# A change to a kernel

A Trainium2 kernel in Tile. Each change is traced through the code before it is run; then its result is given, and at the end why.

## The inputs

From the reference program:

~~~python
D_MODEL = 2048
BATCH = 1
SEQ = 256
DEPTH = 1
NSA_HEADS = 8
NSA_GROUPS = 2
NSA_HPG = NSA_HEADS // NSA_GROUPS
NSA_HD = 128
CMP_LEN = 32
CMP_STRIDE = 16
CMP_HID = 256
SLC_LEN = 64
SLC_TOPK = 16
WINDOW = 512
Q_BLOCK = 128
ML_HEADS = 4
ML_DQK = 128
ML_DV = 256
ML_CHUNK = 64
ML_CONV = 4
D_FF = 5632
FFN_CONV = 3
ALPHA = (2 * DEPTH) ** 0.25
BETA = (8 * DEPTH) ** -0.25
LN_EPS = 1e-5
NEG_INF = -1e30
IN_SIZES = (NSA_HEADS * NSA_HD, 3 * 2 * NSA_GROUPS * NSA_HD, 3 * NSA_HEADS,
            2 * ML_HEADS * ML_DQK, ML_HEADS * ML_DV, 2 * ML_HEADS, ML_HEADS * ML_DV, 2 * D_MODEL)
IN_COLS = (NSA_HEADS * NSA_HD + 3 * 2 * NSA_GROUPS * NSA_HD + 3 * NSA_HEADS
           + 2 * ML_HEADS * ML_DQK + ML_HEADS * ML_DV + 2 * ML_HEADS + ML_HEADS * ML_DV + 2 * D_MODEL)
kernel_name = "nsa_mlstm_convffn_hybrid"
_drawn_inputs = setup_inputs
def setup_inputs(seed: int = 0) -> dict:
    key = jax.random.key(seed)
    ks = jax.random.split(key, 24)
    def nrm(k, shape, scale):
        return jax.random.normal(k, shape, jnp.float32) * scale
    d = D_MODEL
    ml_qk_w = 2 * ML_HEADS * ML_DQK
    f_bias = jnp.linspace(3.0, 6.0, ML_HEADS)[None, :] + nrm(ks[9], (DEPTH, ML_HEADS), 0.1)
    i_bias = nrm(ks[10], (DEPTH, ML_HEADS), 0.1)
    return {
        "x": nrm(ks[0], (BATCH, SEQ, d), 1.0),
        "c": nrm(ks[1], (BATCH, d), 1.0),
        "w_ada": nrm(ks[2], (DEPTH, d, 6 * d), d ** -0.5),
        "b_ada": nrm(ks[3], (DEPTH, 6 * d), 0.01),
        "w_in": nrm(ks[4], (DEPTH, d, IN_COLS), d ** -0.5),
        "cmp_pe": nrm(ks[5], (DEPTH, 2, CMP_LEN, NSA_HD), 0.02),
        "cmp_w1": nrm(ks[6], (DEPTH, 2, CMP_LEN * NSA_HD, CMP_HID), (CMP_LEN * NSA_HD) ** -0.5),
        "cmp_w2": nrm(ks[7], (DEPTH, 2, CMP_HID, NSA_HD), CMP_HID ** -0.5),
        "ml_conv_w": nrm(ks[8], (DEPTH, ML_CONV, ml_qk_w), ML_CONV ** -0.5),
        "ml_conv_b": nrm(ks[11], (DEPTH, ml_qk_w), 0.01),
        "ml_gate_b": jnp.concatenate([i_bias, f_bias], axis=-1),
        "ml_norm_g": 1.0 + nrm(ks[12], (DEPTH, ML_HEADS * ML_DV), 0.02),
        "w_br_nsa": nrm(ks[13], (DEPTH, NSA_HEADS * NSA_HD, d), (NSA_HEADS * NSA_HD) ** -0.5),
        "w_br_ml": nrm(ks[14], (DEPTH, ML_HEADS * ML_DV, d), (ML_HEADS * ML_DV) ** -0.5),
        "w_o": nrm(ks[15], (DEPTH, d, d), BETA * d ** -0.5),
        "w_up": nrm(ks[16], (DEPTH, d, 2 * D_FF), d ** -0.5),
        "ffn_conv_w": nrm(ks[17], (DEPTH, FFN_CONV, D_FF), FFN_CONV ** -0.5),
        "ffn_conv_b": nrm(ks[18], (DEPTH, D_FF), 0.01),
        "w_down": nrm(ks[19], (DEPTH, D_FF, d), BETA * D_FF ** -0.5),
        "ln_g": 1.0 + nrm(ks[20], (DEPTH, 2, d), 0.02),
        "ln_b": nrm(ks[21], (DEPTH, 2, d), 0.01),
    }
def setup_inputs(seed=0):
    import zlib
    import numpy as np
    out = dict(_drawn_inputs(seed))
    spreads = {}
    factors = {'b_ada': 6.782,
     'cmp_pe': 198.59,
     'ml_conv_b': 23.334,
     'ml_norm_g': 92.963,
     'ffn_conv_b': 22.893,
     'ln_b': 3.865}
    for name, (base, spread) in spreads.items():
        noise = np.random.default_rng([zlib.crc32(name.encode()), seed]).standard_normal(out[name].shape)
        drawn = base * np.exp(spread * noise) if base else spread * noise
        out[name] = __import__('jax').numpy.asarray(drawn.astype(out[name].dtype))
    for name, factor in factors.items():
        out[name] = (out[name] * factor).astype(out[name].dtype)
    return out
~~~

## The kernel

This version passes the check below. Parts that the changes do not touch are left out, as marked.

~~~python
from contextlib import ExitStack
import concourse.bass as bass
import concourse.tile as tile
from concourse import mybir
from concourse._compat import with_exitstack
F32 = mybir.dt.float32
F32R = mybir.dt.float32r
AF = mybir.ActivationFunctionType
ALU = mybir.AluOpType
AX = mybir.AxisListType
PSUM = bass.MemoryType.PSUM
P = 128
S = 256
D = 2048
KD = D // P
H, G, HPG, HD = 8, 2, 4, 128
NCMP = 15
CMP_LEN, CMP_STRIDE = 32, 16
MH, MDV = 4, 256
DFF = 5632
KF = DFF // P
ALPHA = 2 ** 0.25
# ... lines 23 to 40 stand in the diff
def build(ctx: ExitStack, tc: tile.TileContext, d, out, dbg=None):
    nc = tc.nc
    dbg = dbg or {}
    def dump(name, ap):
        if name in dbg:
            nc.sync.dma_start(dbg[name], ap)
    p0 = ctx.enter_context(tc.tile_pool(name="p0", bufs=1))
    wp = ctx.enter_context(tc.tile_pool(name="wp", bufs=1))
    psm = ctx.enter_context(tc.tile_pool(name="psm", bufs=4, space=PSUM))
    psa = ctx.enter_context(tc.tile_pool(name="psa", bufs=4, space=PSUM))
    cst = p0.tile([P, C_N], F32, name="cst")
    prm = p0.tile([P, R_N], F32, name="prm")
    nc.sync.dma_start(prm, d["prm"])
    nc.sync.dma_start(cst, d["cst"])
    ident = cst[:, C_ID:C_ID + P]
    upper = cst[:, C_U:C_U + P]
    ones = cst[:, C_ONE:C_ONE + P]
    sel4 = cst[:, C_SEL:C_SEL + 32]
    qsel = cst[:, C_SEL:C_SEL + 1]
    msk = cst[:, C_MASK:C_MASK + P]
    def mm(o, lhsT, rhs, start, stop):
        nc.tensor.matmul(o, lhsT, rhs, start=start, stop=stop)
    def t2(shape, name, dt=F32):
        return p0.tile(shape, dt, name=name, tag="t2", bufs=NT2)
    def bank(pool, name, dt=F32):
        return pool.tile([P, 512], dt, name=name, tag="b")
    def load(src):
        n = src.shape[-1]
        t = wp.tile([P, 1024], F32, name="w", tag="w", bufs=WB[0])
        nc.sync.dma_start(t[:, :n], src)
        return t
# ... lines 72 to 97 left out
    def rstd(var, out_ap, n, nm):
        t = p0.tile([P, 3, 8], F32, name="rs_" + nm, tag="rs", bufs=3)
        v, s, q = t[:, 0, :n], t[:, 1, :n], t[:, 2, :n]
        nc.scalar.activation(s, var, AF.Sqrt, bias=epsc)
        nc.vector.tensor_scalar(v, var, EPS, -0.5, op0=ALU.add, op1=ALU.mult)
        nc.vector.reciprocal(s, s)
        nc.vector.tensor_mul(q, s, s)
        nc.vector.tensor_mul(q, q, v)
        nc.vector.scalar_tensor_tensor(out_ap, q, 1.5, s, op0=ALU.add, op1=ALU.mult)
    cs = p0.tile([P, KD], F32, name="cs")
# ... lines 108 to 180 stand in the diff
            pass
    class Ticker:
        def __init__(self):
            self.q, self.credit = [], 0.0
# ... lines 185 to 191 stand in the diff
                    next(self.q[0])
                except StopIteration:
                    self.q.pop(0)
                    self.credit += 1
        def drain(self):
            while self.q:
                run_all(self.q.pop(0))
            self.credit = 0.0
    tk = Ticker()
    gst = ExitStack()
    pg = gst.enter_context(tc.tile_pool(name="pg", bufs=1))
    hT = p0.tile([P, KD, 2, S], F32R, name="hT", tag="hT")
    nT = pg.tile([P, KD, S], F32, name="nT", tag="u16")
    xt = p0.tile([P, 2, D], F32, name="xt", tag="t16")
# ... lines 206 to 208 left out
    def ln_stats(src, nm):
        st = p0.tile([P, 4, 6], F32, name="st_" + nm, tag="st", bufs=2)
        for c in range(4):
            nc.vector.bn_stats(st[:, c, :], src[:, c * 512:(c + 1) * 512])
        return ln_aggr(st, nm)
    def nmr(mv):
        nc.vector.tensor_scalar(mv[:, 1:2], mv[:, 0:1], mv[:, 2:3], -1.0, op0=ALU.mult, op1=ALU.mult)
    def ln_aggr(st, nm):
        mv = p0.tile([P, 3], F32, name="mv_" + nm, tag="mv", bufs=4)
# ... lines 218 to 228 stand in the diff
        nmr(mvx[t])
    def normalise(c):
        for t in range(2):
            v = xt[:, t, c * 512:(c + 1) * 512]
            nc.scalar.activation(v, v, AF.Identity, bias=mvx[t][:, 1:2], scale=mvx[t][:, 2:3])
    def turn(p):
# ... lines 235 to 247 stand in the diff
            k = 2 * p + i
            if i == 0 and not act:
                nc.vector.tensor_scalar(tmp[:, i, :], src_of(i), modc[:, m_sc, k:k + 1],
                                        modc[:, m_sh, k:k + 1], op0=ALU.mult, op1=ALU.add)
            else:
                nc.scalar.activation(tmp[:, i, :], src_of(i), AF.Identity, bias=modc[:, m_sh, k:k + 1],
                                     scale=modc[:, m_sc, k:k + 1])
        nc.scalar.copy(dst[:, 2 * p:2 * p + 2, 0, :], tmp)
        nc.vector.tensor_sub(dst[:, 2 * p:2 * p + 2, 1, :], tmp, dst[:, 2 * p:2 * p + 2, 0, :])
    gates0 = pg.tile([P, NG0, 512], F32, name="gates0")
    ast = ExitStack()
    pa = ast.enter_context(tc.tile_pool(name="pa", bufs=1))
# ... lines 260 to 265 left out
    accQ = pa.tile([P, H, S], F32, name="accQ")
    accM = pa.tile([P, 8, S], F32, name="accM", tag="m8")
    projA = pa.tile([P, 2, ACOLS], F32, name="projA")
    def conv():
        for b in range(8):
            cw = lambda j: prm[:, R_CW + 4 * b + j:R_CW + 4 * b + j + 1]
            y = t2([P, S], "cvt")
            nc.scalar.activation(y, accM[:, b, :], AF.Identity, bias=prm[:, R_CB + b:R_CB + b + 1],
                                 scale=cw(3))
# ... lines 275 to 279 left out
    kcT = pa.tile([P, 2, 16], F32, name="kcT")
    vcm = pa.tile([16, 2, P], F32, name="vcm")
    def compress():
        gTs = []
        w2t = t2([P, 2, 2, P], "w2t")
# ... lines 285 to 291 stand in the diff
                for g in range(2):
                    nc.vector.tensor_tensor(xe[:, 16 * a:16 * a + 16, g, 0:NCMP],
                                            ch[:, :, g, a:a + NCMP],
                                            pe[:, :, None].to_broadcast([P, 16, NCMP]), op=ALU.add)
            ps = bank(psa, "ps_hid")
            for i in range(8):
                t = load(d["cmp_w1"][kv * 8 + i])
                for l in range(4):
                    mm(ps[32 * l:32 * l + 32, :256],
                       xe[:, 4 * i + l, :, :].rearrange("p g n -> p (g n)"),
                       t[:, l * 256:(l + 1) * 256], i == 0, i == 7)
                yield
            hp = t2([P, 256], "hp")
            nc.vector.tensor_copy(hp, ps[:, :256])
            ps = bank(psa, "ps_hs")
            for ho in range(2):
                mm(ps[:, ho * 32:(ho + 1) * 32], hp[:, ho * P:(ho + 1) * P], sel4, True, True)
            gt = pa.tile([P, 2, 32], F32, name="gT%d" % kv)
            nc.scalar.activation(gt, ps[:, :64].rearrange("p (a b) -> p a b", a=2), AF.Gelu_apprx_tanh)
            gTs.append(gt)
        ps = bank(psa, "ps_kc")
        for ho in range(2):
            mm(ps[:, :32], w2t[:, 0, ho, :], gTs[0][:, ho, :], ho == 0, ho == 1)
        nc.vector.tensor_copy(kcT, ps[:, :32].rearrange("p (a b) -> p a b", a=2))
        ps = bank(psa, "ps_vc")
        for g in range(2):
            for ho in range(2):
                mm(ps[:16, g * P:(g + 1) * P], gTs[1][:, ho, g * 16:(g + 1) * 16], w2t[:, 1, ho, :],
                   ho == 0, ho == 1)
        nc.vector.tensor_copy(vcm, ps[:16, :2 * P].rearrange("p (a b) -> p a b", a=2))
    def dest_b(i):
        if i < 2:
            return accC[:, 2 * i:2 * i + 2, :], None
        if i < 4:
            return KT[:, i - 2].rearrange("p t w k -> p w t k"), "kt"
        if i < 8:
# ... lines 328 to 358 stand in the diff
                for k in range(kn):
                    mm_b(ps[:, (b % 2) * S:(b % 2 + 1) * S], wh, wl, bb * kn + k, hT, k0 + k,
                         k == 0, k == kn - 1)
                if b % 2 == 1:
                    dst, kind = dest_b(b // 2)
                    src = (ps.rearrange("p (w t k) -> p w t k", w=2, t=2) if kind
                           else ps.rearrange("p (a b) -> p a b", a=2))
                    if gi == 0:
                        nc.scalar.copy(dst, src)
# ... lines 368 to 397 stand in the diff
    dump("projA", projA)
    def wide(w, i0, kt, xt, rate, nm):
        r = []
        for b in range(2):
            ps = bank(psm, "ps_" + nm)
            for hf in range(kt):
                wh, wl = load_split(w[i0 + b * kt + hf])
                for k in range(8):
                    mm_c(ps, wh, wl, k, xt[b], hf * 8 + k, hf == 0 and k == 0,
                         hf == kt - 1 and k == 7)
                tk.tick(rate)
            r.append(ps)
        return r
    def narrow(dst, pss):
# ... lines 412 to 418 stand in the diff
                wh, wl = load_split(w[i0 + b * kt + hf])
# ... lines 420 to 500 stand in the diff
        (nc.vector.tensor_copy if nev[0] % NEV == 0 else nc.scalar.copy)(dst, src)
    def nsa_probs(g, t):
        Pt = []
        l8 = pa.tile([P, 4, 2], F32, name="l8", tag="l8", bufs=2)
        nm = pa.tile([P, 4, 2], F32, name="nm", tag="nm", bufs=2)
        mr = maskr[:, None, :]
        for b in range(2 if t == 0 else 4):
# ... lines 508 to 527 left out
            if t == 0:
                for i in range(2):
                    for w in range(2):
                        nc.scalar.activation(pt[:, i, w, :], src[:, i, w, :], AF.Exp,
                                             bias=nm[:, 2 * b + i, w:w + 1], scale=SCALE,
                                             accum_out=l8[:, 2 * b + i, w:w + 1])
            else:
                for w in range(2):
                    nc.scalar.activation(pt[:, :, w, :], src[:, :, w, :], AF.Exp,
                                         bias=nm[:, b, w:w + 1], scale=SCALE,
                                         accum_out=l8[:, b, w:w + 1])
        nc.vector.reciprocal(l8, l8)
        nc.vector.tensor_mul(l8, l8, gview[:, t, g * HPG:(g + 1) * HPG, 1:3])
        for b, pt in enumerate(Pt):
            if t == 0:
                sc = l8[:, 2 * b:2 * b + 2, :, None].to_broadcast([P, 2, 2, P])
            else:
                sc = l8[:, b, None, :, None].to_broadcast([P, 2, 2, P])
            nc.vector.tensor_tensor(pt, pt, sc, op=ALU.mult)
# ... lines 547 to 578 stand in the diff
            mm(ps[:, c0:c0 + cn], ident[0:4, h:h + 1].to_broadcast([4, P]), nT4[:, t0:t0 + cn], True, False)
            mm(ps[:, c0:c0 + P], maskr, identr, False, True)
        W = t2([P, 384], "W%d" % h)
        nc.scalar.activation(W[:, :256], ps[:, :256], AF.Exp, bias=uc[:, 0, h:h + 1])
        nc.scalar.activation(W[:, 256:384], ps[:, 256:384], AF.Exp, bias=uc[:, 1, h:h + 1])
        ps = bank(psa, "ps_S")
# ... lines 585 to 603 left out
    def ml_norm():
        nc.vector.scalar_tensor_tensor(rr, den, -1.0, den, op0=ALU.mult, op1=ALU.max)
        nc.vector.tensor_tensor(rr, rr, em, op=ALU.max)
# ... lines 607 to 615 left out
        for h in range(MH):
            for t in range(2):
                nc.scalar.activation(num[:, h, t, :], num[:, h, t, :], AF.Identity,
                                     bias=vr[:, t, h:h + 1], scale=rs[:, t, h:h + 1])
                nc.vector.tensor_mul(num[:, h, t, :], num[:, h, t, :],
                                     so[:, t, h * MDV:(h + 1) * MDV])
    def ml_out(h):
        ps = bank(psa, "ps_yT")
        for c in range(2):
            for t in range(2):
                nc.tensor.transpose(ps[:, (2 * c + t) * P:(2 * c + t + 1) * P],
                                    num[:, h, t, c * P:(c + 1) * P], ident)
        src = ps.rearrange("p (c s) -> p c s", c=2)
# ... lines 629 to 639 stand in the diff
    fill(1)
    ml_norm()
# ... lines 642 to 662 stand in the diff
        if j < NG0:
            gt = gates0[:, j, :]
        else:
            gt = t2([P, 512], "gt")
            nc.scalar.activation(gt, merge_pair(j, RATES[1]), AF.Sigmoid)
        tmp = t2([P, 512], "mt")
        ps = paired(d["w_br"], j * 2, 1, (y_nsaT, y_mlT), RATES[1], "br")
# ... lines 670 to 675 left out
    lnr = pg.tile([P, 2, D], F32, name="lnr", tag="u16")
    def load_x():
        for t in range(2):
            nc.sync.dma_start(xz[:, t, :], d["x"][t * P:(t + 1) * P, :])
    def load_ln(dst, i):
        nc.sync.dma_start(dst[:, 0, :], d["ln_g"][i:i + 1, :].to_broadcast([P, D]))
        nc.sync.dma_start(dst[:, 1, :], d["ln_b"][i:i + 1, :].to_broadcast([P, D]))
# ... lines 683 to 693 left out
    def proj_rows(xT, kn, w, base, grow, first, st, hold, rate, nm, hooks=()):
# ... lines 695 to 711 left out
        for c in range(2):
# ... lines 713 to 715 left out
            for k0 in range(0, kn, 4):
# ... lines 717 to 729 left out
                for j in range(m):
                    k = k0 + j
                    for t in range(1 if hold and c == 1 else 2):
                        mm_a(pss[t][:, :256], xT, k, t, wh[:, j], wl[:, j], k == 0, k == kn - 1)
            if hold and c == 1:
                residual(pss[0], 0, c0, 256, grow, first, st)
                for k0, m, wh, wl in held:
# ... lines 737 to 748 stand in the diff
                                       op0=ALU.subtract, op1=ALU.mult)
        nc.vector.scalar_tensor_tensor(z, z, mv[:, 2:3], lb[:, c * 512:(c + 1) * 512],
                                       op0=ALU.mult, op1=ALU.add)
# ... lines 752 to 760 stand in the diff
            affine(mv, t, c, lnr[:, 0, :], lnr[:, 1, :])
            nc.vector.bn_stats(st2[:, c, :], xz[:, t, c * 512:(c + 1) * 512])
        m = ln_aggr(st2, "n%d" % t)
        nmr(m)
        mv2.append(m)
    dump("x1", xz)
    h2T = p0.tile([P, KD, 2, S], F32R, name="h2T", tag="hT")
    for c in range(4):
# ... lines 769 to 779 stand in the diff
            for i in range(2):
                for t in range(2):
                    b = 2 * pp + i
                    nc.tensor.transpose(ps[:, (2 * i + t) * P:(2 * i + t + 1) * P],
                                        n2[t][:, b * P:(b + 1) * P], ident)
# ... lines 785 to 788 left out
    pf = ctx.enter_context(tc.tile_pool(name="pf", bufs=1))
    KH = KF // 2
    uTt = pf.tile([P, KH, 2, S], F32R, name="uTt")
    g2 = pf.tile([P, D], F32, name="g2")
    lnr2 = pf.tile([P, 2, D], F32, name="lnr2")
# ... lines 794 to 800 stand in the diff
        for i in (1, 0):
            sh = 2 - i
            nc.vector.scalar_tensor_tensor(av[:, sh:], ag[:, :S - sh], fw(i), av[:, sh:],
                                           op0=ALU.mult, op1=ALU.add)
        nc.scalar.activation(av, av, AF.Silu)
        nc.vector.tensor_mul(av, av, ag[:, S:])
        u = uTt[:, j % KH]
        nc.scalar.copy(u[:, 0, :], av)
# ... lines 809 to 821 stand in the diff
    hold3 = p0.tile([P, KD, 2, 256], F32R, name="hold3", tag="hT")
# ... lines 823 to 829 stand in the diff
            nc.sync.dma_start(out[t * P:(t + 1) * P, c * 512:(c + 1) * 512],
                              xz[:, t, c * 512:(c + 1) * 512])
def _pack_rows(w):
    import numpy as np
    K = w.shape[0]
# ... lines 835 to 850 left out
def pack(inputs):
# ... lines 852 to 862 left out
    for t in range(2):
        ok = (CMP_STRIDE * n[None, :] + CMP_LEN - 1 <= (t * P + i)[:, None]) & (n[None, :] < NCMP)
        c[:, C_CADD + 16 * t:C_CADD + 16 * t + 16] = np.where(ok, 0.0, NEG)
        c[:, C_C01 + 16 * t:C_C01 + 16 * t + 16] = ok
    c[:, C_SEL:C_SEL + 32] = (i % 32)[:, None] == np.arange(32)[None, :]
# ... lines 868 to 874 stand in the diff
    q[:, R_FB:R_FB + KF] = f["ffn_conv_b"][0].reshape(KF, P).T
    q[:, R_PE:R_PE + 64] = f["cmp_pe"][0].transpose(2, 0, 1).reshape(P, 64)
    r["prm"] = q
    r["b_ada"] = f["b_ada"]
    r["ml_norm_g"] = f["ml_norm_g"]
# ... lines 880 to 908 stand in the diff
        ta.append(_pack_a(ac[rows], AW))
    r["w_in_b"] = np.concatenate(tb)
    r["w_in_a"] = np.concatenate(ta)
    mg = np.stack([_pack_b(w[:, 5664:7712], 8), _pack_b(w[:, 7712:], 8)], 1)
    r["w_mg"] = mg.reshape(64, P, 1024)
# ... lines 914 to 920 stand in the diff
    w1 = f["cmp_w1"][0].reshape(2, 8, 4, P, 256)
    r["cmp_w1"] = w1.transpose(0, 1, 3, 2, 4).reshape(16, P, 1024)
    r["cmp_w2"] = f["cmp_w2"][0].reshape(2, 2, P, P).transpose(2, 0, 1, 3).reshape(P, 512)
    return {k: np.ascontiguousarray(v) for k, v in r.items()}
def kernel(**inputs):
# ... lines 926 to 941 left out
~~~

## The check

Each version is built for the chip and then run in the instruction-level simulator with its race detector on. The run must end, and the outputs must be finite and agree with the reference within bounds. A version can fail by a data race, a semaphore race, a deadlock, NaN or inf, wrong values, a read of memory that it has not written, or a refusal by the build. The simulator fills memory that was never written with NaN and refuses most reads of bytes that still belong to an earlier tile. Tile gives a tile its slot at its first write; tiles of one tag take their slots in the order in which the code first writes them, while other ready work may be reordered; a deadlock over slots is found when the kernel is built.

## Change 1, to the kernel above

~~~diff
--- before.py
+++ after.py
@@ -23,18 +23,20 @@
 EPS = 1e-5
 NEG = -1e30
 SCALE = HD ** -0.5
-GROUPS = [[0, 1], [2, 3], [4, 5], [6, 7]]
 NBLK = 24
 NDOWN = 3 * 11 + 2 * 6
 NEV = 100
+GR = (0.85, 0.7)
+UR = 0.5
 NT2 = 5
-RATES = (1.1, 0.7, 0.3, 1)
-WB = (5, 4, 4)
+RATES = (1.0, 0.75, 0.3)
+WB = (6, 4, 4)
 NG0 = 8
-PE_UNITS = (0,)
+FIRST = 14
+F0 = 1
 ACOLS = 2592
 AW = 432
-A_IF, A_V, A_MV, A_MO = 24, 32, 544, 1568
+A_MO, A_G, A_IF, A_V, A_MV = 0, 1024, 1048, 1056, 1568
 C_ID, C_U, C_ONE, C_MASK, C_CADD, C_C01, C_SEL, C_N = 0, 128, 256, 384, 512, 544, 576, 608
 (R_C, R_BADA, R_CW, R_CB, R_FW, R_FB, R_PE, R_N) = (0, 16, 112, 144, 152, 284, 328, 392)
 @with_exitstack
@@ -108,73 +110,47 @@
     nc.scalar.activation(cs, prm[:, R_C:R_C + KD], AF.Silu)
     modc = p0.tile([P, 6, KD], F32, name="modc")
     def ada_partial(u):
-        acc = [p0.tile([P, 512], F32, name="acc%d" % i, tag="acc%d" % i) for i in range(2)]
-        for i in range(8):
-            t = load(d["w_ada"][u * 8 + i])
-            for j in range(2):
-                sc = cs[:, 2 * i + j:2 * i + j + 1]
-                w = t[:, j * 512:(j + 1) * 512]
-                if i == 0:
-                    nc.vector.tensor_scalar(acc[j], w, sc, None, op0=ALU.mult)
-                else:
-                    nc.vector.scalar_tensor_tensor(acc[j], w, sc, acc[j], op0=ALU.mult, op1=ALU.add)
-            if i < 7:
+        acc = p0.tile([P, 1024], F32, name="acc", tag="acc")
+        for k in range(KD):
+            t = load(d["w_ada"][u * KD + k])
+            if k == 0:
+                nc.vector.tensor_scalar(acc, t, cs[:, 0:1], None, op0=ALU.mult)
+            else:
+                nc.vector.scalar_tensor_tensor(acc, t, cs[:, k:k + 1], acc, op0=ALU.mult, op1=ALU.add)
+            if k < KD - 1:
                 yield
         yield acc
-    def ada_pe(u):
-        ps = bank(psa, "ps_adp")
-        ts = []
-        for i in range(8):
-            ts.append(load(d["w_ada"][u * 8 + i]))
-            if i % 2:
-                for q in range(4):
-                    k = 2 * i - 2 + q
-                    mm(ps[32 * q:32 * q + 32, :], cs[:, k:k + 1].to_broadcast([P, 32]),
-                       ts[q // 2][:, (q % 2) * 512:(q % 2 + 1) * 512], k < 4, k >= 12)
-                ts = []
-            if i < 7:
+    def ada_cols(u, m_sh, m_sc, q):
+        for acc in ada_partial(u):
+            if acc is None:
                 yield
-        acc = t2([P, 512], "adp")
-        nc.scalar.copy(acc, ps)
-        yield acc
-    def spread(acc, pe, nm):
-        ps = bank(psa, nm)
-        if pe:
-            mm(ps, qsel.to_broadcast([P, P]), acc, True, True)
-        else:
-            for j in range(2):
-                mm(ps, ones, acc[j], j == 0, j == 1)
-        return ps
-    def ada_cols(u, m_sh, m_sc, p):
-        pe = u in PE_UNITS
-        for r in (ada_pe if pe else ada_partial)(u):
-            if r is None:
-                yield
-        acc = r
-        ps = spread(acc, pe, "ps_ada")
-        junk = t2([P, P], "dg")
-        for b in range(4):
-            k = 2 * p + b % 2
-            m = m_sh if b < 2 else m_sc
-            nc.vector.scalar_tensor_tensor(junk, ps[:, b * P:(b + 1) * P], 1.0, ident, op0=ALU.mult,
-                                           op1=ALU.mult, accum_out=modc[:, m, k:k + 1])
+        ps = bank(psa, "ps_ada")
+        raw = p0.tile([P, 2, 4], F32, name="raw", tag="raw", bufs=2)
+        for i in range(2):
+            mm(ps[32 * i:32 * i + 32, :], ones[:, 0:32], acc[:, i * 512:(i + 1) * 512], True, True)
+        row = t2([64, 512], "row")
+        nc.scalar.copy(row, ps[0:64, :])
+        for i in range(2):
+            nc.scalar.dma_start(raw[:, i, :], row[32 * i:32 * i + 1, :].rearrange("o (p i) -> p (o i)", i=4))
+        yield
         for i, m in ((0, m_sh), (1, m_sc)):
-            c0 = m * KD + 2 * p
-            nc.vector.tensor_add(modc[:, m, 2 * p:2 * p + 2], modc[:, m, 2 * p:2 * p + 2],
-                                 prm[:, R_BADA + c0:R_BADA + c0 + 2])
-        nc.vector.tensor_scalar(modc[:, m_sc, 2 * p:2 * p + 2], modc[:, m_sc, 2 * p:2 * p + 2],
+            c0 = m * KD + 4 * q
+            nc.vector.tensor_add(modc[:, m, 4 * q:4 * q + 4], raw[:, i, :],
+                                 prm[:, R_BADA + c0:R_BADA + c0 + 4])
+        nc.vector.tensor_scalar(modc[:, m_sc, 4 * q:4 * q + 4], modc[:, m_sc, 4 * q:4 * q + 4],
                                 1.0, None, op0=ALU.add)
         yield
     def ada_rows(u, dst, col, c):
-        pe = u in PE_UNITS
-        for r in (ada_pe if pe else ada_partial)(u):
-            if r is None:
+        for acc in ada_partial(u):
+            if acc is None:
                 yield
-        acc = r
-        bt = t2([P, 512], "badar")
-        nc.sync.dma_start(bt, d["b_ada"][0:1, col:col + 512].to_broadcast([P, 512]))
-        ps = spread(acc, pe, "ps_adar")
-        nc.vector.tensor_add(dst[:, c * 512:(c + 1) * 512], ps, bt)
+        for i in range(2):
+            c0 = c * 1024 + i * 512
+            bt = t2([P, 512], "badar")
+            nc.sync.dma_start(bt, d["b_ada"][0:1, col + c0:col + c0 + 512].to_broadcast([P, 512]))
+            ps = bank(psa, "ps_adar")
+            mm(ps, ones, acc[:, i * 512:(i + 1) * 512], True, True)
+            nc.vector.tensor_add(dst[:, c0:c0 + 512], ps, bt)
         yield
     def run_all(g):
         for _ in g:
@@ -185,7 +161,7 @@
         def add(self, g, front=False):
             self.q.insert(min(1, len(self.q)) if front else len(self.q), g)
         def tick(self, n):
-            self.credit += n
+            self.credit = self.credit + n if self.q else 0.0
             while self.credit >= 1 and self.q:
                 self.credit -= 1
                 try:
@@ -218,11 +194,9 @@
         nc.vector.bn_aggr(mv[:, 0:2], st)
         rstd(mv[:, 1:2], mv[:, 2:3], 1, nm)
         return mv
-    first = [ada_cols(p, 0, 1, p) for p in GROUPS[0]]
-    for g_ in first[:-1]:
-        run_all(g_)
-    for _ in range(6):
-        next(first[-1])
+    first = ada_cols(0, 0, 1, 0)
+    for _ in range(FIRST):
+        next(first)
     mvx = []
     for t in range(2):
         mvx.append(ln_stats(xt[:, t, :], "x%d" % t))
@@ -235,13 +209,14 @@
         ps = bank(psa, "ps_nT")
         for i in range(2):
             for t in range(2):
-                nc.tensor.transpose(ps[:, (2 * i + t) * P:(2 * i + t + 1) * P],
-                                    xt[:, t, (2 * p + i) * P:(2 * p + i + 1) * P], ident)
+                q, b = divmod(2 * p + i, 4)
+                v = xt[:, t, q * 512:(q + 1) * 512].rearrange("s (c b) -> s b c", b=4)
+                nc.tensor.transpose(ps[:, (2 * i + t) * P:(2 * i + t + 1) * P], v[:, b, :], ident)
         nc.scalar.copy(nT[:, 2 * p:2 * p + 2, :], ps.rearrange("p (a b) -> p a b", a=2))
     normalise(0)
     for p in range(2):
         turn(p)
-    run_all(first[-1])
+    run_all(first)
     def modulate(dst, src_of, m_sh, m_sc, p, act):
         tmp = t2([P, 2, S], "hm")
         for i in range(2):
@@ -285,7 +260,7 @@
         nc.sync.dma_start(w2t, d["cmp_w2"].rearrange("p (a b c) -> p a b c", a=2, b=2))
         for kv in range(2):
             xe = pa.tile([P, 32, 2, 16], F32, name="xe", tag="xe")
-            nc.vector.memset(xe, 0.0)
+            nc.gpsimd.memset(xe, 0.0)
             ch = accC[:, 2 * kv:2 * kv + 2, :].rearrange("p g (n q) -> p q g n", q=16)
             for a in range(2):
                 pe = prm[:, R_PE + 32 * kv + 16 * a:R_PE + 32 * kv + 16 * a + 16]
@@ -328,31 +303,103 @@
             return accQ[:, 2 * i - 8:2 * i - 6, :], None
         return accM[:, 2 * i - 16:2 * i - 14, :], None
     tb = ta = 0
-    def ada_mod(p):
-        if p not in GROUPS[0]:
-            yield from ada_cols(p, 0, 1, p)
+    def modulate_in(p):
         modulate(hT, lambda i: nT[:, 2 * p + i, :], 0, 1, p, True)
-        yield
-    for p in GROUPS[0]:
-        run_all(ada_mod(p))
+    def ada_mod(q):
+        yield from ada_cols(q, 0, 1, q)
+        for p in (2 * q, 2 * q + 1):
+            modulate_in(p)
+            yield
+    for p in range(2):
+        modulate_in(p)
     for c in range(1, 4):
         normalise(c)
     for p in range(2, 8):
         turn(p)
-    for gi, prs in enumerate(GROUPS):
-        nxt = GROUPS[gi + 1] if gi + 1 < len(GROUPS) else []
+    gsig = pa.tile([P, 2, 24], F32, name="gsig")
+    gview = gsig.rearrange("p t (h b) -> p t h b", b=3)
+    so = projA[:, :, A_MO:A_MO + 1024]
+    gb = pa.tile([P, 8], F32, name="gb")
+    nc.sync.dma_start(gb, d["ml_gate_b"][0:1, :].to_broadcast([P, 8]))
+    gif = pa.tile([P, 2, 8], F32, name="gif")
+    sm = pa.tile([P, 8, 2, 4], F32, name="sm")
+    lf, mn, fc, uc, mc, em, den, rr = [sm[:, i] for i in range(8)]
+    sc8 = pa.tile([P, 3, 16], F32, name="sc8")
+    cadd = cst[:, C_CADD:C_CADD + 32].rearrange("p (t n) -> p t n", t=2)
+    c01 = cst[:, C_C01:C_C01 + 32].rearrange("p (t n) -> p t n", t=2)
+    def gate_steps(misc):
+        mT, nT4 = misc[0:4, 0, :], misc[0:4, 1, :]
+        Pc = misc[:, 2, :].rearrange("p (t h n) -> p t h n", t=2, h=H)
+        Pf = Pc.rearrange("p t h n -> p (t h) n")
+        nc.scalar.activation(gsig, projA[:, :, A_G:A_G + 24], AF.Sigmoid)
+        nc.scalar.activation(so, so, AF.Sigmoid)
+        nc.vector.tensor_tensor(gif, projA[:, :, A_IF:A_IF + 8], gb[:, None, :].to_broadcast([P, 2, 8]),
+                                op=ALU.add)
+        nc.vector.tensor_scalar(mn, gif[:, :, 4:8], 0.0, None, op0=ALU.min)
+        nc.vector.scalar_tensor_tensor(lf, gif[:, :, 4:8], -1.0, gif[:, :, 4:8], op0=ALU.mult, op1=ALU.min)
+        nc.scalar.activation(lf, lf, AF.Exp)
+        nc.scalar.activation(lf, lf, AF.Ln, bias=1.0)
+        nc.vector.tensor_sub(lf, mn, lf)
+        yield
+        ps = bank(psa, "ps_F")
+        mm(ps[:, 0:4], upper, lf[:, 0, :], True, True)
+        mm(ps[:, 4:8], ones, lf[:, 0, :], True, False)
+        mm(ps[:, 4:8], upper, lf[:, 1, :], False, True)
+        nc.vector.tensor_copy(fc, ps[:, :8].rearrange("p (a b) -> p a b", a=2))
+        nc.vector.tensor_sub(uc, gif[:, :, 0:4], fc)
+        yield
+        ps = bank(psa, "ps_uT")
+        for t in range(2):
+            nc.tensor.transpose(ps[:4, t * P:(t + 1) * P], uc[:, t, :], ident)
+        uT = t2([4, S], "uT")
+        nc.vector.tensor_copy(uT, ps[:4, :S])
+        nc.vector.tensor_tensor_scan(mT, uT, uT, 0.0, op0=ALU.max, op1=ALU.max)
+        yield
+        ps = bank(psa, "ps_mc")
+        for t in range(2):
+            nc.tensor.transpose(ps[:, t * 4:(t + 1) * 4], mT[:, t * P:(t + 1) * P], ident[:4, :4])
+        nc.vector.tensor_add(mc, fc, ps[:, :8].rearrange("p (a b) -> p a b", a=2))
+        nc.scalar.activation(em, mc, AF.Exp, scale=-1.0)
+        nc.vector.tensor_scalar(nT4, mT, -1.0, None, op0=ALU.mult)
+        yield
+        ps = bank(psa, "ps_sc")
+        for t in range(2):
+            for h in range(H):
+                mm(ps[:, (t * H + h) * 16:(t * H + h + 1) * 16], accQ[:, h, t * P:(t + 1) * P],
+                   kcT[:, h // HPG, :], True, True)
+        nc.vector.tensor_tensor(Pc, ps[:, :256].rearrange("p (t h n) -> p t h n", t=2, h=H),
+                                cadd[:, :, None, :].to_broadcast([P, 2, H, 16]), op=ALU.add)
+        nc.vector.tensor_reduce(sc8[:, 0, :], Pf, axis=AX.X, op=ALU.max)
+        nc.vector.tensor_tensor(Pf, Pf, sc8[:, 0, :, None].to_broadcast([P, 16, 16]), op=ALU.subtract)
+        nc.scalar.activation(Pf, Pf, AF.Exp, scale=SCALE)
+        nc.vector.tensor_reduce(sc8[:, 1, :], Pf, axis=AX.X, op=ALU.add)
+        nc.vector.reciprocal(sc8[:, 1, :], sc8[:, 1, :])
+        nc.vector.tensor_mul(sc8[:, 2, :].rearrange("p (t h) -> p t h", t=2),
+                             sc8[:, 1, :].rearrange("p (t h) -> p t h", t=2), gview[:, :, :, 0])
+        nc.vector.tensor_tensor(Pc, Pc, c01[:, :, None, :].to_broadcast([P, 2, H, 16]), op=ALU.mult)
+        nc.vector.tensor_tensor(Pf, Pf, sc8[:, 2, :, None].to_broadcast([P, 16, 16]), op=ALU.mult)
+        ngr = pa.tile([P, 1024], F32, name="ngr", tag="xe")
+        nc.sync.dma_start(ngr, d["ml_norm_g"][0:1, :].to_broadcast([P, 1024]))
+        for t in range(2):
+            nc.vector.tensor_mul(so[:, t, :], so[:, t, :], ngr)
+        yield
+    for gi in range(4):
+        nxt = gi < 3
         if nxt:
-            for p in nxt:
-                tk.add(ada_mod(p))
-        rate = 8.8 * len(nxt) / (12 * len(prs)) if nxt else 0.9
-        kn = 2 * len(prs)
-        k0 = 2 * prs[0]
-        nb = 8 // kn
-        for b0 in range(0, NBLK, nb):
+            tk.add(ada_mod(gi + 1))
+        comp = []
+        def work():
+            if comp and next(comp[0], 1) is None:
+                return
+            comp.clear()
+            tk.tick(GR[0] if nxt else GR[1])
+        kn = 4
+        k0 = 4 * gi
+        for b0 in range(0, NBLK, 2):
             wh, wl = load_split(d["w_in_b"][tb])
             tb += 1
-            tk.tick(rate)
-            for bb in range(nb):
+            work()
+            for bb in range(2):
                 b = b0 + bb
                 if b % 2 == 0:
                     ps = bank(psm, "ps_b")
@@ -368,30 +415,41 @@
                     else:
                         nc.vector.tensor_add(dst, src, dst)
                     if not nxt and b == 3:
-                        tk.add(compress())
-                        for p in range(8):
-                            tk.add(ada_cols(12 + p, 3, 4, p))
+                        comp.append(compress())
+                        for q in range(4):
+                            tk.add(ada_cols(6 + q, 3, 4, q))
                     if not nxt and b == NBLK - 1:
                         conv()
         for c in range(6):
             pss = [bank(psm, "ps_a%d" % t) for t in range(2)]
-            for pi in range(len(prs)):
+            for pi in range(2):
                 wh, wl = load_split(d["w_in_a"][ta])
                 ta += 1
-                tk.tick(rate)
+                work()
                 for i in range(2):
                     k = k0 + 2 * pi + i
                     for t in range(2):
                         mm_a(pss[t][:, :AW], hT, k, t, wh[:, i * AW:(i + 1) * AW],
                              wl[:, i * AW:(i + 1) * AW], k == k0, k == k0 + kn - 1)
+                if not nxt and c > 2:
+                    next(steps, None)
             for t in range(2):
                 dst = projA[:, t, c * AW:(c + 1) * AW]
                 if gi == 0:
                     nc.scalar.copy(dst, pss[t][:, :AW])
                 else:
                     nc.vector.tensor_add(dst, pss[t][:, :AW], dst)
+            if not nxt:
+                if c == 2:
+                    while comp:
+                        work()
+                    misc = pa.tile([P, 4, S], F32, name="misc", tag="c4")
+                    steps = gate_steps(misc)
+                    next(steps)
         if nxt:
             tk.drain()
+    for _ in steps:
+        pass
     dump("hT", hT.bitcast(F32))
     dump("accC", accC)
     dump("accQ", accQ)
@@ -412,7 +470,7 @@
         for b, ps in enumerate(pss):
             nc.scalar.copy(dst[:, b * S:(b + 1) * S], ps[:, S:])
             nc.vector.tensor_add(dst[:, b * S:(b + 1) * S], ps[:, :S], dst[:, b * S:(b + 1) * S])
-    def paired(w, i0, kt, xt, rate, nm):
+    def paired_gen(w, i0, kt, xt, nm):
         ps = bank(psm, "ps_" + nm)
         for b in range(2):
             for hf in range(kt):
@@ -420,81 +478,30 @@
                 for k in range(8):
                     mm_b(ps[:, b * S:(b + 1) * S], wh, wl, k, xt[b], hf * 8 + k, hf == 0 and k == 0,
                          hf == kt - 1 and k == 7)
+                yield
+        yield ps
+    def paired(w, i0, kt, xt, rate, nm):
+        for ps in paired_gen(w, i0, kt, xt, nm):
+            if ps is None:
                 tk.tick(rate)
         return ps
     def merge_pair(j, rate):
         return paired(d["w_mg"], j * 4, 2, (hT, hT), rate, "mg")
-    fill_state = [0]
+    def fill_gen():
+        for j in range(NG0):
+            for ps in paired_gen(d["w_mg"], j * 4, 2, (hT, hT), "mg"):
+                if ps is None:
+                    yield
+            nc.scalar.copy(gates0[:, j, :], ps)
+    filler = fill_gen()
     def fill(n):
         for _ in range(n):
-            j = fill_state[0]
-            if j < NG0:
-                nc.scalar.copy(gates0[:, j, :], merge_pair(j, RATES[0]))
-                fill_state[0] += 1
+            if next(filler, 1) is None:
+                tk.tick(RATES[0])
     y_nsaT = pg.tile([P, H, 2, S], F32R, name="y_nsaT", tag="u16")
     y_mlT = p0.tile([P, 8, 2, S], F32R, name="y_mlT", tag="t16")
-    misc = pa.tile([P, 4, S], F32, name="misc", tag="c4")
-    gsig = pa.tile([P, 2, 24], F32, name="gsig")
-    nc.scalar.activation(gsig, projA[:, :, 0:24], AF.Sigmoid)
-    so = projA[:, :, A_MO:A_MO + 1024]
-    nc.scalar.activation(so, so, AF.Sigmoid)
-    ngr = pa.tile([P, 1024], F32, name="ngr", tag="xe")
-    nc.sync.dma_start(ngr, d["ml_norm_g"][0:1, :].to_broadcast([P, 1024]))
-    for t in range(2):
-        nc.vector.tensor_mul(so[:, t, :], so[:, t, :], ngr)
-    gb = pa.tile([P, 8], F32, name="gb")
-    nc.sync.dma_start(gb, d["ml_gate_b"][0:1, :].to_broadcast([P, 8]))
-    gif = pa.tile([P, 2, 8], F32, name="gif")
-    nc.vector.tensor_tensor(gif, projA[:, :, A_IF:A_IF + 8], gb[:, None, :].to_broadcast([P, 2, 8]),
-                            op=ALU.add)
-    sm = pa.tile([P, 8, 2, 4], F32, name="sm")
-    lf, mn, fc, uc, mc, em, den, rr = [sm[:, i] for i in range(8)]
-    nc.vector.tensor_scalar(mn, gif[:, :, 4:8], 0.0, None, op0=ALU.min)
-    nc.vector.scalar_tensor_tensor(lf, gif[:, :, 4:8], -1.0, gif[:, :, 4:8], op0=ALU.mult, op1=ALU.min)
-    nc.scalar.activation(lf, lf, AF.Exp)
-    nc.scalar.activation(lf, lf, AF.Ln, bias=1.0)
-    nc.vector.tensor_sub(lf, mn, lf)
-    ps = bank(psa, "ps_F")
-    mm(ps[:, 0:4], upper, lf[:, 0, :], True, True)
-    mm(ps[:, 4:8], ones, lf[:, 0, :], True, False)
-    mm(ps[:, 4:8], upper, lf[:, 1, :], False, True)
-    nc.vector.tensor_copy(fc, ps[:, :8].rearrange("p (a b) -> p a b", a=2))
-    nc.vector.tensor_sub(uc, gif[:, :, 0:4], fc)
-    ps = bank(psa, "ps_uT")
-    for t in range(2):
-        nc.tensor.transpose(ps[:4, t * P:(t + 1) * P], uc[:, t, :], ident)
-    uT = t2([4, S], "uT")
-    nc.vector.tensor_copy(uT, ps[:4, :S])
-    mT = misc[0:4, 0, :]
-    nc.vector.tensor_tensor_scan(mT, uT, uT, 0.0, op0=ALU.max, op1=ALU.max)
-    ps = bank(psa, "ps_mc")
-    for t in range(2):
-        nc.tensor.transpose(ps[:, t * 4:(t + 1) * 4], mT[:, t * P:(t + 1) * P], ident[:4, :4])
-    nc.vector.tensor_add(mc, fc, ps[:, :8].rearrange("p (a b) -> p a b", a=2))
-    nc.scalar.activation(em, mc, AF.Exp, scale=-1.0)
-    dump("mc", mc)
+    nT4 = misc[0:4, 1, :]
     Pc = misc[:, 2, :].rearrange("p (t h n) -> p t h n", t=2, h=H)
-    sc8 = pa.tile([P, 3, 16], F32, name="sc8")
-    ps = bank(psa, "ps_sc")
-    for t in range(2):
-        for h in range(H):
-            mm(ps[:, (t * H + h) * 16:(t * H + h + 1) * 16], accQ[:, h, t * P:(t + 1) * P],
-               kcT[:, h // HPG, :], True, True)
-    cadd = cst[:, C_CADD:C_CADD + 32].rearrange("p (t n) -> p t n", t=2)
-    c01 = cst[:, C_C01:C_C01 + 32].rearrange("p (t n) -> p t n", t=2)
-    nc.vector.tensor_tensor(Pc, ps[:, :256].rearrange("p (t h n) -> p t h n", t=2, h=H),
-                            cadd[:, :, None, :].to_broadcast([P, 2, H, 16]), op=ALU.add)
-    Pf = Pc.rearrange("p t h n -> p (t h) n")
-    nc.vector.tensor_reduce(sc8[:, 0, :], Pf, axis=AX.X, op=ALU.max)
-    nc.vector.tensor_tensor(Pf, Pf, sc8[:, 0, :, None].to_broadcast([P, 16, 16]), op=ALU.subtract)
-    nc.scalar.activation(Pf, Pf, AF.Exp, scale=SCALE)
-    nc.vector.tensor_reduce(sc8[:, 1, :], Pf, axis=AX.X, op=ALU.add)
-    nc.vector.reciprocal(sc8[:, 1, :], sc8[:, 1, :])
-    gview = gsig.rearrange("p t (h b) -> p t h b", b=3)
-    nc.vector.tensor_mul(sc8[:, 2, :].rearrange("p (t h) -> p t h", t=2),
-                         sc8[:, 1, :].rearrange("p (t h) -> p t h", t=2), gview[:, :, :, 0])
-    nc.vector.tensor_tensor(Pc, Pc, c01[:, :, None, :].to_broadcast([P, 2, H, 16]), op=ALU.mult)
-    nc.vector.tensor_tensor(Pf, Pf, sc8[:, 2, :, None].to_broadcast([P, 16, 16]), op=ALU.mult)
     nev = [0]
     def evac(dst, src):
         nev[0] += 1
@@ -547,32 +554,32 @@
         return Pt
     def nsa_out(g, t, Pt):
         psy = bank(psa, "ps_y")
-        first = True
-        for tt in range(t + 1):
-            for w in range(2):
-                ps = bank(psa, "ps_pT")
-                for hh in range(HPG):
-                    src = Pt[hh // 2][:, hh % 2, w, :] if t == 0 else Pt[hh][:, tt, w, :]
-                    nc.tensor.transpose(ps[:, hh * P:(hh + 1) * P], src, ident)
-                pT = t2([P, 512], "pT")
-                evac(pT, ps)
-                v0 = A_V + (w * 2 + g) * P
-                mm(psy, projA[:, tt, v0:v0 + P], pT, first, False)
-                first = False
-        ps = bank(psa, "ps_cT")
-        for hh in range(HPG):
-            nc.tensor.transpose(ps[:16, hh * P:(hh + 1) * P], Pc[:, t, g * HPG + hh, :], ident)
-        pT = t2([P, 512], "pT")
-        evac(pT[:16], ps[:16])
-        mm(psy, vcm[:, g, :], pT[:16], False, True)
+        blocks = [(tt, w) for tt in range(t + 1) for w in range(2)] + [None]
+        late = None
+        for i, blk in enumerate(blocks):
+            n = P if blk else 16
+            ps = bank(psa, "ps_pT")
+            for hh in range(HPG):
+                if blk is None:
+                    src = Pc[:, t, g * HPG + hh, :]
+                else:
+                    src = Pt[hh // 2][:, hh % 2, blk[1], :] if t == 0 else Pt[hh][:, blk[0], blk[1], :]
+                nc.tensor.transpose(ps[:n, hh * P:(hh + 1) * P], src, ident)
+            pT = t2([P, 512], "pT")
+            evac(pT[:n], ps[:n])
+            if late is not None:
+                late()
+            v = vcm[:, g, :] if blk is None else projA[:, blk[0], A_V + (blk[1] * 2 + g) * P:
+                                                       A_V + (blk[1] * 2 + g + 1) * P]
+            late = lambda v=v, pT=pT, n=n, i=i: mm(psy, v, pT[:n], i == 0, i == len(blocks) - 1)
+            yield
+        late()
         src = psy.rearrange("p (h k) -> p h k", h=HPG)
         hi = y_nsaT[:, g * HPG:(g + 1) * HPG, 0, t * P:(t + 1) * P]
         nc.scalar.copy(hi, src)
         nc.vector.tensor_sub(y_nsaT[:, g * HPG:(g + 1) * HPG, 1, t * P:(t + 1) * P], src, hi)
     stm = pa.tile([P, MH, 2, 6], F32, name="stm")
     mvm = pa.tile([P, MH, 2, 2], F32, name="mvm")
-    nT4 = misc[0:4, 1, :]
-    nc.vector.tensor_scalar(nT4, mT, -1.0, None, op0=ALU.mult)
     def ml_weights(h):
         ps = bank(psa, "ps_w")
         for c0, cn, t0 in ((0, 256, 0), (256, 128, 128)):
@@ -629,11 +636,11 @@
         hi = y_mlT[:, 2 * h:2 * h + 2, 0, :]
         nc.scalar.copy(hi, src)
         nc.vector.tensor_sub(y_mlT[:, 2 * h:2 * h + 2, 1, :], src, hi)
+    fill(F0)
     Ws = []
     for h in range(MH):
         Ws.append(ml_weights(h))
-        if h == 1:
-            fill(1)
+        fill(1)
     num = pa.tile([P, MH, 2, MDV], F32, name="num", tag="m8")
     for h in range(MH):
         ml_num(h, Ws[h])
@@ -642,21 +649,21 @@
     for g in range(G):
         for t in range(2):
             Pt = nsa_probs(g, t)
-            tk.tick(RATES[3])
-            fill(1)
-            nsa_out(g, t, Pt)
+            fill(2)
+            for _ in nsa_out(g, t, Pt):
+                fill(1)
             if t == 0:
                 for h in range(2 * g, 2 * g + 2):
                     ml_out(h)
-    fill(NG0)
+    fill(4 * NG0)
     dump("y_nsaT", y_nsaT.bitcast(F32))
     dump("y_mlT", y_mlT.bitcast(F32))
     ast.close()
     mst = ExitStack()
     pm = mst.enter_context(tc.tile_pool(name="pm", bufs=1))
     g1 = pm.tile([P, D], F32, name="g1")
-    for c in (3, 2, 1, 0):
-        tk.add(ada_rows(8 + c, g1, 2 * D + c * 512, c), True)
+    for c in (1, 0):
+        tk.add(ada_rows(4 + c, g1, 2 * D, c), True)
     mgT = pm.tile([P, KD, 2, S], F32R, name="mgT")
     nc.scalar.activation(gates0, gates0, AF.Sigmoid)
     for j in range(KD):
@@ -737,12 +744,10 @@
                     for j in range(m):
                         k = k0 + j
                         mm_a(pss[1][:, :256], xT, k, 1, wh[:, j], wl[:, j], k == 0, k == kn - 1)
-                yield
                 residual(pss[1], 1, c0, 256, grow, first, st)
             else:
                 for t in range(2):
                     residual(pss[t], t, c0, 256, grow, first, st)
-        yield
     def affine(mv, t, c, lg, lb):
         z = xz[:, t, c * 512:(c + 1) * 512]
         nc.vector.scalar_tensor_tensor(z, z, mv[:, 0:1], lg[:, c * 512:(c + 1) * 512],
@@ -752,9 +757,10 @@
     st = [p0.tile([P, 8, 6], F32, name="st1_%d" % t, tag="st1_%d" % t) for t in range(2)]
     hold1 = p0.tile([P, KD, 2, 256], F32R, name="hold1", tag="hT")
     mv2 = []
-    for t, _ in enumerate(proj_rows(
-            mgT, KD, d["w_o"], 0, g1, True, st, lambda k, m: (hold1[:, k:k + m, 0], hold1[:, k:k + m, 1]),
-            RATES[2], "o", ((4, load_x), (12, lambda: load_ln(lnr, 0)), (22, tk.drain)))):
+    proj_rows(mgT, KD, d["w_o"], 0, g1, True, st,
+              lambda k, m: (hold1[:, k:k + m, 0], hold1[:, k:k + m, 1]), RATES[2], "o",
+              ((4, load_x), (12, lambda: load_ln(lnr, 0)), (22, tk.drain)))
+    for t in range(2):
         mv = ln_aggr(st[t], "z%d" % t)
         st2 = p0.tile([P, 4, 6], F32, name="st2_%d" % t)
         for c in range(4):
@@ -769,11 +775,13 @@
         n2 = [t2([P, 512], "n2") for _ in range(2)]
         for t in range(2):
             z = xz[:, t, c * 512:(c + 1) * 512]
+            n2t = n2[t].rearrange("s (b c) -> s c b", b=4)
+            z = z.rearrange("s (c b) -> s c b", b=4)
             if t == 0:
-                nc.scalar.activation(n2[t], z, AF.Identity, bias=mv2[t][:, 1:2],
+                nc.scalar.activation(n2t, z, AF.Identity, bias=mv2[t][:, 1:2],
                                      scale=mv2[t][:, 2:3])
             else:
-                nc.vector.tensor_scalar(n2[t], z, mv2[t][:, 2:3], mv2[t][:, 1:2],
+                nc.vector.tensor_scalar(n2t, z, mv2[t][:, 2:3], mv2[t][:, 1:2],
                                         op0=ALU.mult, op1=ALU.add)
         for pp in range(2):
             ps = bank(psa, "ps_n2")
@@ -794,7 +802,7 @@
     hold2 = pf.tile([P, KH - KD, 2, 256], F32R, name="hold2")
     def up(j):
         ag = t2([P, 512], "ag")
-        narrow(ag, wide(d["w_up"], j * 4, 2, (h2T, h2T), 0.4, "up"))
+        narrow(ag, wide(d["w_up"], j * 4, 2, (h2T, h2T), UR, "up"))
         fw = lambda i: prm[:, R_FW + 3 * j + i:R_FW + 3 * j + i + 1]
         av = t2([P, S], "av")
         nc.scalar.activation(av, ag[:, :S], AF.Identity, bias=prm[:, R_FB + j:R_FB + j + 1], scale=fw(2))
@@ -809,13 +817,12 @@
         nc.vector.tensor_sub(u[:, 1, :], av, u[:, 0, :])
     for j in range(KH):
         up(j)
-        if j == 0:
-            for c in range(4):
-                tk.add(ada_rows(20 + c, g2, 5 * D + c * 512, c))
+        if j == 2:
+            for c in range(2):
+                tk.add(ada_rows(10 + c, g2, 5 * D, c))
     tk.drain()
     load_ln(lnr2, 1)
-    for _ in proj_rows(uTt, KH, d["w_down"], 0, g2, True, None, None, 0, "d"):
-        pass
+    proj_rows(uTt, KH, d["w_down"], 0, g2, True, None, None, 0, "d")
     for j in range(KH, KF):
         up(j)
     st3 = [p0.tile([P, 8, 6], F32, name="st3_%d" % t, tag="st1_%d" % t) for t in range(2)]
@@ -823,7 +830,8 @@
     def hold(k, m):
         h = hold3[:, k:k + m] if k < KD else hold2[:, k - KD:k - KD + m]
         return h[:, :, 0], h[:, :, 1]
-    for t, _ in enumerate(proj_rows(uTt, KH, d["w_down"], NDOWN, g2, False, st3, hold, 0, "d")):
+    proj_rows(uTt, KH, d["w_down"], NDOWN, g2, False, st3, hold, 0, "d")
+    for t in range(2):
         mv = ln_aggr(st3[t], "o%d" % t)
         for c in range(4):
             affine(mv, t, c, lnr2[:, 0, :], lnr2[:, 1, :])
@@ -868,7 +876,7 @@
     r["cst"] = c
     q = np.zeros((P, R_N), np.float32)
     q[:, R_C:R_C + KD] = f["c"][0].reshape(KD, P).T
-    q[:, R_BADA:R_BADA + 96] = f["b_ada"][0].reshape(96, P).T
+    q[:, R_BADA:R_BADA + 96] = f["b_ada"][0].reshape(24, P, 4).transpose(1, 0, 2).reshape(P, 96)
     q[:, R_CW:R_CW + 32] = f["ml_conv_w"][0].reshape(4, 8, P).transpose(2, 1, 0).reshape(P, 32)
     q[:, R_CB:R_CB + 8] = f["ml_conv_b"][0].reshape(8, P).T
     q[:, R_FW:R_FW + 3 * KF] = f["ffn_conv_w"][0].reshape(3, KF, P).transpose(2, 1, 0).reshape(P, 3 * KF)
@@ -880,29 +888,28 @@
     r["ml_gate_b"] = f["ml_gate_b"]
     r["ln_g"] = f["ln_g"][0]
     r["ln_b"] = f["ln_b"][0]
-    wa = f["w_ada"][0].reshape(8, 2, P, 6, 4, 512)
-    wpair = f["w_ada"][0].reshape(8, 2, P, 6, 8, 256)
+    wa = f["w_ada"][0].reshape(KD, P, 6, D)
     units = []
-    for p in range(8):
-        units.append(np.concatenate([wpair[:, :, :, 0, p], wpair[:, :, :, 1, p]], -1))
-    for p in range(4):
-        units.append(wa[:, :, :, 2, p])
-    for p in range(8):
-        units.append(np.concatenate([wpair[:, :, :, 3, p], wpair[:, :, :, 4, p]], -1))
-    for p in range(4):
-        units.append(wa[:, :, :, 5, p])
-    r["w_ada"] = np.stack(units).transpose(0, 1, 3, 2, 4).reshape(24 * 8, P, 1024)
-    w = f["w_in"][0]
+    for m in (0, 2, 3, 5):
+        if m in (0, 3):
+            units += [np.concatenate([wa[:, :, m, q * 512:(q + 1) * 512],
+                                      wa[:, :, m + 1, q * 512:(q + 1) * 512]], -1) for q in range(4)]
+        else:
+            units += [wa[:, :, m, c * 1024:(c + 1) * 1024] for c in range(2)]
+    r["w_ada"] = np.stack(units).reshape(12 * KD, P, 1024)
+    def turned(w):
+        return w.reshape(4, P, 4, -1).transpose(0, 2, 1, 3).reshape(D, -1)
+    w = turned(f["w_in"][0])
     kv = lambda br, k, g: w[:, 1024 + ((br * 2 + k) * 2 + g) * P:1024 + ((br * 2 + k) * 2 + g + 1) * P]
     bc = [kv(0, 0, 0), kv(0, 0, 1), kv(0, 1, 0), kv(0, 1, 1),
           kv(1, 0, 0), kv(2, 0, 0), kv(1, 0, 1), kv(2, 0, 1), w[:, :1024], w[:, 2584:3608]]
     bc = np.concatenate(bc, 1)
-    ac = np.concatenate([w[:, 2560:2584], w[:, 4632:4640], kv(1, 1, 0), kv(1, 1, 1),
-                         kv(2, 1, 0), kv(2, 1, 1), w[:, 3608:4632], w[:, 4640:5664]], 1)
+    ac = np.concatenate([w[:, 4640:5664], w[:, 2560:2584], w[:, 4632:4640], kv(1, 1, 0), kv(1, 1, 1),
+                         kv(2, 1, 0), kv(2, 1, 1), w[:, 3608:4632]], 1)
     tb, ta = [], []
-    for prs in GROUPS:
-        rows = slice(prs[0] * 2 * P, (prs[-1] + 1) * 2 * P)
-        kn = 2 * len(prs)
+    for gi in range(4):
+        rows = slice(gi * 4 * P, (gi + 1) * 4 * P)
+        kn = 4
         nb = 8 // kn
         a = _pack_b(bc[rows], kn).reshape(NBLK // nb, nb, P, kn * P)
         tb.append(a.transpose(0, 2, 1, 3).reshape(NBLK // nb, P, 1024))
@@ -914,7 +921,7 @@
     br = np.stack([_pack_b(f["w_br_nsa"][0], 8)[:, 0], _pack_b(f["w_br_ml"][0], 8)[:, 0]], 1)
     r["w_br"] = br.reshape(32, P, 1024)
     r["w_o"] = _pack_rows(f["w_o"][0])
-    up = f["w_up"][0]
+    up = turned(f["w_up"][0])
     r["w_up"] = np.stack([_pack_b(up[:, :DFF], 8), _pack_b(up[:, DFF:], 8)], 1).reshape(KF * 4, P, 1024)
     dn = f["w_down"][0]
     r["w_down"] = np.concatenate([_pack_rows(dn[:DFF // 2]), _pack_rows(dn[DFF // 2:])])
~~~

### Trace

1. Hunks in order.
 - Constants: `WB[0]` 5→6, `A_*` reordered, `FIRST`, `F0`, `GR`, `UR`.
 - `ada_partial`: one `[P,1024]` `acc`. `ada_cols`: ones matmuls into partitions 0-31 and 32-63 of one psa bank, `row` (t2), two ACT-queue DMAs into `raw`. `ada_rows`: 1024 columns per unit.
 - `turn`, the `n2` normalise, `turned`, `R_BADA`: a new feature order.
 - `xe` memset goes to gpsimd.
 - Projection loop: `work()`, `gate_steps`, and `misc` (tag c4) allocated inside.
 - `paired_gen`, `fill_gen`, finer `fill`. `nsa_out`: generator with a late matmul.
 - `proj_rows`: no longer a generator.
 - Host packing of `w_ada` and `w_in_a`.

2. Feature order. `turn` takes k=4q+b from columns q*512+4c+b: `rearrange("s (c b) -> s b c", b=4)`. So `nT[c,k,s]` holds x[s,512q+4c+b]. For k=0: columns 0,4,…,508; k=6: q=1, b=2; k=15: q=3, b=3. `turned` sends row 512q+4c+b to (4q+b)*128+c by `transpose(0, 2, 1, 3)`, which agrees. `raw[p,i]` should hold row element 4p+i, and it goes to `modc[:, m, 4q+i]`, again 512q+4p+i. The bias `reshape(24, P, 4).transpose(1, 0, 2)` puts chunk m*4+q, element 4p+i, at column m*16+4q+i, the slice read. `w_mg` is cut from the turned `w`, and `w_up` is turned. In the second norm, `n2t` writes position b*128+c from z element 4c+b, so transposed block b matches k=4*chunk+b. All consistent.

3. Unit numbering. `for m in (0, 2, 3, 5)` gives 4+2+4+2=12 units: shift/scale 0-3, g1 4-5, second shift/scale 6-9, g2 10-11. The calls use `ada_cols(gi+1)`, `ada_rows(4 + c`, `ada_cols(6 + q`, `ada_rows(10 + c`. 12*16=192 tiles, index `u * KD + k` tops out at 191.

4. Is the `ada_cols` matmul legal? Output `ps[32*i:32*i+32, :]` with 32 stationary columns, 512 fp32 wide: one bank. Each `start` clears only its own quadrant, as the Trainium skill's PSUM page says for zero regions, and different column tiles may share a bank. `row` is copied from `ps[0:64]`, all written.

5. The DMA `row[32 * i:32 * i + 1, :].rearrange("o (p i) -> p (o i)", i=4)`. The source has leading step 4 elements, count 128, then 1×4: 16-byte runs within one partition. Destination `raw[:, i, :]` is 128 partitions × 16 bytes. Does the leading dim misaddress? The Trainium skill's DMA page warns about non-leading dims that step whole partitions, and about runs past the row; the last element here is 4*127+3=511, inside the row, and no later dim steps a partition. The same page also says that the DGE takes the partition from dim 0, and that a plain transposed form is refused; whether this form lowers as a flat row walk is not stated. This is the least settled operand. Dtypes are equal and the ACT queue is HWDGE. Tile orders copy, DMA and `tensor_add`.

6. Generator reach. `first` advances 14 of 15 None yields, then `run_all(first)` finishes it before `modulate_in`. `acc` has one slot, but units run one at a time: `tick` touches only `q[0]`, `add(..., True)` inserts at index 1. No two accumulators are live together.

7. Projection loop, gi=3. `compress` is appended at b=3 (b0=2). `work()` runs for b0=4..22, 10 times, and 6 times for c=0..2: 16 yields, the whole count of its two 8-load loops. At c=2 `while comp: work()` runs its tail, writing `kcT` and `vcm`. Then `misc` takes c4 (the left-out `accC` declaration is presumably its partner): compress's reads of `accC` are already emitted, and `dump("accC")` emits nothing without dbg. `ngr` on tag xe comes after the last `xe` use too.

8. What does the first gate step read? `so` 0:1024, `A_G` 1024:1048, `A_IF` 1048:1056. After c=2, columns 0:1296 are final. `A_V` 1056:1568 and `A_MV` 1568:2592 are read later. Host `ac` uses the same order: 1024+24+8+512+1024=2592. Step five needs `accQ`, complete after the b loop, and `kcT`, complete by step 7. Six `next(steps, None)` calls cover the remaining four yields and the end. `mT` becomes local; printed later code uses `nT4` and `Pc`, redefined from the same bytes.

9. Is `g1` written before use? ada_cols costs 17 nexts, ada_rows 16. Before the insert: 7*0.7=4.9 plus 32 fills=36.9 credits, so units 6 and 7 are done and 8 has used 2. Queue: 8, row 0, row 1, 9. The merge loop gives (16*2+8*4)*0.75=48; needed 15+16+16=47. Even if row 1 slips, the drain hook at 22 stands. Row 0, read first, ends near credit 31. Unit 9 is drained there as well, before `h2T`.

10. `fill_gen` has 8*4=32 yields. The final copy needs a 33rd next; `fill(F0)` plus `fill(4 * NG0)` already exceeds it, so `gates0[:, 7, :]` is written. One psm bank stays open across yields, of four. Its b=1 start comes after b=0 is complete.

11. `nsa_out`. t=0: blocks (0,0),(0,1),None; t=1: five. `late` binds `v, pT, n, i` as defaults, so i=0 starts and the last stops. Banks: psy, two ps_pT and one ps_ada, at most 4. Can t2 lock up? If four Pt tiles live there too, pT0 fills the fifth slot and `row` or pT1 waits for mm(0). That matmul waits only for evac 0 and PE work that does not read `row` or pT1, so the slot frees.

12. Ws hold four t2 slots, and a `row` in between takes the fifth and leaves after its DMA.

13. `proj_rows` without yields: the caller now computes both t after it. Its former two yields matched t=0,1 exactly, so no hidden third is implied. `residual(pss[1], ...)` still runs, and `st` is full before `ln_aggr`.

14. Space. Growth is 4096 for w and 64 for raw. Final phase, visible: p0 about 68000+1200, wp 24576 plus 32768 if splits are 4 KiB each, pf 45056+8192+16384+12288=81920; about 208500 of about 212,800. The attention phase: p0 69216, wp 57344, pg 32768, large pa tiles 49408, small about 2800, giving 211536 before left-out tiles. Margin is about 1,300 bytes and hidden tiles prevent a proper total; nothing printed exceeds the limit.

15. The gpsimd memset is SBUF only; the DVE writes follow as a tracked dependency.

16. Weighing: indices, first writes and credits close. The riskiest new access is the `row`→`raw` DMA, held by element 511 staying in the row and the order closing in step 2; second is space. No certain fault is found, so a pass is forecast, with a build refusal the main alternative.

Verdict before the run: it passes the check (chance of passing: 77 in 100).

### Result

The version was refused by the build.

~~~text
ValueError: I-185: neuron-cc cannot compile the DMA traced at kernel.py:134. Its source access pattern on row_183 is [[4, 128], [1, 4]] ([step, count] in elements, after Bass reshaped it to match the other side), starting at element 0. Dim 0 has a step of 4, but dim 0 on SB visits partitions, which are 512 elements apart in this tensor. To stay inside one partition, make that partition dim 0 with a count of 1 and put the steps in later dims, for example tile[p : p + 1, :].rearrange("o (a b) -> o a b", b=...). To visit several partitions, step a multiple of 512 elements, or issue one DMA for each step of dim 0.
  line 947, in kernel: r = _run(nc, [arrays], core_ids=[0])
~~~

## Trying a fix

The message refuses the source of the transfer from `row` to `raw` in `ada_cols`: its pattern is [[4, 128], [1, 4]] from element 0, with dim 0 stepping 4. On SBUF dim 0 visits partitions, and one partition of `row` is 512 elements. The string `"o (p i) -> p (o i)"`, new in the change, puts `p` first and folds the real partition axis `o` away. That 4*127+3=511 stays in the row does not help, because the step of 4 sits in the partition's place. A repair can keep one partition as dim 0, count 1, and leave the steps of 4 and 1 to later dims. The destination `raw[:, i, :]` already has its 128 partitions in front, so only the source needs changing. No other printed DMA reorders an SBUF row this way.

~~~diff
--- before.py
+++ after.py
@@ -132,5 +132,5 @@
         nc.scalar.copy(row, ps[0:64, :])
         for i in range(2):
-            nc.scalar.dma_start(raw[:, i, :], row[32 * i:32 * i + 1, :].rearrange("o (p i) -> p (o i)", i=4))
+            nc.scalar.dma_start(raw[:, i, :], row[32 * i:32 * i + 1, :].rearrange("o (p i) -> o p i", i=4))
         yield
         for i, m in ((0, m_sh), (1, m_sc)):
~~~

The source becomes one partition, then 128 steps of 4, then 4 elements: the same 512 values in the same order, so `raw[p, i]` still receives element 4p+i. Slots and counts are unchanged. The source is now three-dimensional against a two-dimensional destination; the message's own example suggests that this is accepted, but a shape refusal is possible. A later fault may also have been hidden behind this refusal. Chance of passing: 70 in 100.

The patched version passed the check.

The run confirms that the three-dimensional source made by `"o (p i) -> o p i"` is accepted against `raw[:, i, :]`, and the check then finds no space, slot or value fault; the patched version was not run on a chip. The patch cures the fault for the check, where the build's refusal was the only objection. It adds no order and gives up no part of the change. No other printed place needs mending.

## Why change 1 failed

The Trainium skill's DMA page gives the rule that decides the case: the DGE takes the partition from dim 0 alone and applies later steps inside that partition's row. Here dim 0 stepped 4 elements in rows of 512, so it named no partition, and the build refused it. Before the change no DMA stood here: `ada_cols` picked the columns out of PSUM with `scalar_tensor_tensor` against `ident` and `accum_out`, so no SBUF row had to be rearranged for a transfer.

On a chip. The build refuses this version, so no program exists and nothing reaches a chip.

The trace in hindsight. Step 5 went wrong. It derived the refused pattern correctly ("The source has leading step 4 elements, count 128, then 1×4") and recalled both that the DGE takes the partition from dim 0 and that a plain transposed form is refused. It then answered a different question, whether a later dim steps a partition and whether element 511 stays in the row. Comparing the step of dim 0 with the row length of `t2([64, 512], "row")` would have shown the fault.

Step 16 then held the DMA by "element 511 staying in the row", which bounds the bytes but says nothing of the dim that selects partitions. Its second worry, space, did not come true: the patched version passed.

Step 9 holds: 7*0.7+32=36.9 credits finish units 6 and 7 at 34 and leave 2 for unit 8, so 15 remaining is right. Step 10 slips in one word: `fill(F0)` plus `fill(4 * NG0)` is 1+32=33 calls, which reaches the 33rd next but does not exceed it. The other printed fills, 4+1+24 calls, put the total above it, so its conclusion stands.

To carry over. When a change adds a DMA whose SBUF side is rearranged so that a free dim comes first, write out the [step, count] list and check that dim 0 steps a whole number of the tile's rows or keeps the partition with a count of 1; staying inside the row is not enough.
